# A change to a kernel

A Trainium2 kernel in raw Bass. Each change is traced through the code before it is run; then its result is given, and at the end why.

## The inputs

From the reference program:

~~~python
D_MODEL = 1024
BATCH = 1
SEQ = 1024
DEPTH = 1
SSD_HEADS = 8
SSD_HEAD_DIM = 64
SSD_INNER = SSD_HEADS * SSD_HEAD_DIM
SSD_GROUPS = 2
SSD_STATE = 128
SSD_CONV = 4
SSD_CHUNK = 128
SSD_XBC = SSD_INNER + 2 * SSD_GROUPS * SSD_STATE
DT_MIN = 0.001
DT_MAX = 0.1
MLA_HEADS = 8
MLA_NOPE = 64
MLA_ROPE = 32
MLA_QK = MLA_NOPE + MLA_ROPE
MLA_V = 64
MLA_Q_RANK = 256
MLA_KV_RANK = 128
MLA_INNER = MLA_HEADS * MLA_V
ROPE_THETA = 10000.0
ATTN_BLOCK = 128
MAX_POS_OFFSET = 4096
D_MIX = SSD_INNER + MLA_INNER
IN_SPLITS = (SSD_INNER, SSD_XBC, SSD_HEADS, MLA_Q_RANK, MLA_KV_RANK, MLA_ROPE)
D_IN_PROJ = sum(IN_SPLITS)
MOE_GROUPS = 4
MOE_EXPERTS_PER_GROUP = 8
MOE_EXPERTS = MOE_GROUPS * MOE_EXPERTS_PER_GROUP
MOE_TOP_K = 2
MOE_FF = 256
N_MOD = 6
EPS = 1e-6
kernel_name = "hymba_ssd_mla_hmoe_block"
~~~

The reference program's inputs, by name, type and shape:

~~~text
x: float32 [1, 1024, 1024]
c: float32 [1, 1024]
positions: int32 [1, 1024]
ada_w: float32 [1, 1024, 6144]
ada_b: float32 [1, 6144]
pre_norm_mix: float32 [1, 1024]
post_norm_mix: float32 [1, 1024]
pre_norm_ffn: float32 [1, 1024]
post_norm_ffn: float32 [1, 1024]
w_in: float32 [1, 1024, 1960]
conv_w: float32 [1, 4, 1024]
conv_b: float32 [1, 1024]
dt_bias: float32 [1, 8]
a_log: float32 [1, 8]
d_skip: float32 [1, 8]
ssd_norm: float32 [1, 512]
q_norm: float32 [1, 256]
w_uq: float32 [1, 256, 8, 96]
kv_norm: float32 [1, 128]
w_ukv: float32 [1, 128, 8, 128]
mla_out_norm: float32 [1, 512]
w_out: float32 [1, 1024, 1024]
w_group_router: float32 [1, 1024, 4]
b_group_router: float32 [1, 4]
w_expert_router: float32 [1, 1024, 32]
b_expert_router: float32 [1, 4, 8]
w_gate: float32 [1, 32, 1024, 256]
w_up: float32 [1, 32, 1024, 256]
w_down: float32 [1, 32, 256, 1024]
~~~

## The kernel

This version passes the check below. Parts that the changes do not touch are left out, as marked.

~~~python
import math
from contextlib import ExitStack
import numpy as np
import concourse.bass as bass
from concourse import mybir
F32 = mybir.dt.float32
BF16 = mybir.dt.bfloat16
I32 = mybir.dt.int32
ALU = mybir.AluOpType
ACT = mybir.ActivationFunctionType
AX_X = mybir.AxisListType.X
P = 128
# ... lines 13 to 18 left out
def hybrid_block(nc, x, c, positions, ada_w, ada_b, pre_norm_mix, post_norm_mix, pre_norm_ffn,
# ... lines 20 to 22 left out
    _, T, D = x.shape
    NT = T // P
    KC = D // P
    H = dt_bias.shape[1]
    TAPS, CH = conv_w.shape[1:]
    NCT = CH // P
    IN_SSD = ssd_norm.shape[1]
# ... lines 30 to 32 left out
    RQ, MH, QK = w_uq.shape[1:]
    RKV = w_ukv.shape[1]
# ... lines 35 to 37 left out
    ROPE = QK - NOPE
    HR = ROPE // 2
    QC = RQ // P
    REST = H + RQ + RKV + ROPE
    NG, EPG = b_expert_router.shape[1:]
# ... lines 43 to 46 left out
    HALF = 512
    NH2 = T // HALF
    SCALE = QK ** -0.5
    ctx = ExitStack()
    with ctx:
# ... lines 52 to 54 left out
        def keep(name, shape, dt=F32):
            n = int(np.prod(shape[1:])) * (2 if dt == BF16 else 4)
            t = nc.alloc_sbuf_tensor_at(name, shape, dt, offset=at[0])
            at[0] += (n + 31) // 32 * 32
            return t
        ident = keep("ident", [P, P])
        ones = keep("ones", [P, P])
# ... lines 62 to 67 left out
        G1 = keep("G1", [P, D])
        A2 = keep("A2", [P, D])
# ... lines 70 to 79 stand in the diff
        conv_col = keep("conv_col", [P, (TAPS + 1) * NCT])
        pos_i = keep("pos_i", [NT, P], I32)
        pos_f = keep("pos_f", [NT, P])
        pos_col = keep("pos_col", [P, NT])
# ... lines 84 to 90 left out
        assert at[0] - FRONT >= 4 * D
        dtb = keep("dtb", [P, H])
        a_row = keep("a_row", [P, H])
        dsk = keep("dsk", [P, H])
        qn_col = keep("qn_col", [P, QC])
        kvn_col = keep("kvn_col", [P, 1])
        minus_half = keep("minus_half", [P, NT])
# ... lines 98 to 104 stand in the diff
        row_inv = keep("row_inv", [P, 2, NT // 2, 2])
        HT = P // 2
# ... lines 107 to 117 left out
        def place(name, off, shape, dt=F32):
            return nc.alloc_sbuf_tensor_at(name, shape, dt, offset=REGION + off)
        W_IN_B = KC * w_in.shape[2] * 4
        R_A = 0
        R_HT = W_IN_B
        R_X = R_HT + KC * T * 4
        R_Z = R_X + (NCT * (T + PAD) * 4 + 31) // 32 * 32
        R_U = R_Z + NT * IN_SSD * 4
# ... lines 126 to 140 stand in the diff
        ada_row = place("ada_row", R_U, [1, 2 * D])
        uq_nope = place("uq_nope", R_S + 8192, [P, QC, MH, NOPE])
        uq_pe = place("uq_pe", R_S + 12288, [P, QC, MH, ROPE])
        uk_nope = place("uk_nope", R_S, [P, MH, NOPE])
        uv_w = place("uv_w", R_S + 2048, [P, MH, V])
# ... lines 146 to 189 left out
        before = front("before", 2176, [P, NT, E])
# ... lines 191 to 234 left out
        PS = ctx.enter_context(nc.psum_tensor("PS", [P, 8, HALF], F32))
        BANK = [PS[:, i, :] for i in range(8)]
        def on_pe(t):
            return sum(1 for v in PE_TILES if v < t)
        def pe_sum(t):
            n = PE_TILES.index(t) % 4 * 2
# ... lines 241 to 247 stand in the diff
            kpeT_done kpe_act kpe_dve kpe_copied pad_zeroed qpe_done qpeT_done qpe_act qpe_dve v_done v_read
            qk_done max_done exp_done pT_done pT_dve pT_act pv_done inv_done o_copied oT_done o_read dt_pos dt_exp a_exp adt_done cums_done cums_read cums_exp ssd_xT ssd_cb ssd_rows
# ... lines 250 to 263 stand in the diff
            kpeT_done kpe_act kpe_dve kpe_copied pad_zeroed qpe_done qpeT_done qpe_act qpe_dve v_done v_read w_up_loaded trig_done c_sq_done angle_done""".split()
        S.update({new: S[old] for new, old in zip(LATE, EARLY, strict=False)})
        assert len(LATE) <= len(EARLY)
        block_in = nc.Block()
        block = block_in.__enter__()
# ... lines 269 to 286 stand in the diff
        GROUPS = UNITS // (2 * QUAD)
        QPE = MH * ROPE
# ... lines 289 to 301 left out
        def _(sp):
            def load_ada(n):
                part, k = n // KC, n % KC
# ... lines 305 to 339 stand in the diff
                sp.dma_start(uq_pe[:, k, :, :], uq_v[:, k, :, NOPE:]).then_inc(S["w_up_loaded"], 16)
            sp.dma_start(uk_nope[:, :, :], w_ukv[0][:, :, 0:NOPE]).then_inc(S["w_up_loaded"], 16)
# ... lines 342 to 344 left out
            sp.dma_start(w_r[:, :, 0:NG], w_group_router[0].rearrange("(p k) n -> p k n", k=KC)).then_inc(S["w_r_loaded"], 16)
            sp.dma_start(w_r[:, :, NG:], w_expert_router[0].rearrange("(p k) n -> p k n", k=KC)).then_inc(S["w_r_loaded"], 16)
        pool_steps = [0]
        def inverse_root(pool, q, t, ready, value, n=1, done="rstd_done"):
            pool.wait_ge(ready, value)
            pool_steps[0] += 1
            pool.tensor_scalar(rstd[:, q:q + n, t], stat[:, q:q + n, t], EPS, None, ALU.add).then_inc(S["pool_step"], 1)
            pool.wait_ge(S["pool_step"], pool_steps[0])
# ... lines 353 to 355 left out
        def _(pool):
            def link(ins):
                pool_steps[0] += 1
                ins.then_inc(S["pool_step"], 1)
                pool.wait_ge(S["pool_step"], pool_steps[0])
# ... lines 361 to 383 left out
            for t_, v_ in ((G1, post_norm_mix), (A2, pre_norm_ffn), (G2, post_norm_ffn)):
                pool.dma_start(t_[:, :], rows(v_[0])).then_inc(S["rows_loaded"], 16)
# ... lines 386 to 395 left out
            pool.wait_ge(S["kpe_act"], NH2)
            pool.wait_ge(S["kpe_dve"], NH2)
# ... lines 398 to 418 left out
            pool.wait_ge(S["a_exp"], 1)
            link(pool.tensor_tensor(f(adt), f(dt_all), a_row[:, :].unsqueeze(1).to_broadcast([P, NT, H]), ALU.mult))
# ... lines 421 to 441 stand in the diff
                act.wait_ge(S[f"x_loaded{t}"], 16)
                if t:
                    act.wait_ge(S["sq_done"], t)
                act.activation(junk[:, :], x_in[t][:, :], ACT.Square, scale=D ** -0.5,
                               accum_out=stat[:, 0, t:t + 1]).then_inc(S["sq_done"], 1)
            def raw_half(t):
                act.wait_ge(S["xT_done"], t + 1)
                act.activation(hT[:, 0:KC // 2, t * P:(t + 1) * P], BANK[t % 2 * 2].rearrange("p (k n) -> p k n", n=P), ACT.Copy)\
                    .then_inc(S["hT_act"], 1)
            def hT_half(t):
                act.wait_ge(S["xT_done"], t + 1)
                for k in range(KC // 2):
                    last = act.activation(hT[:, k, t * P:(t + 1) * P], BANK[t % 2 * 2][:, k * P:(k + 1) * P],
                                          ACT.Identity, scale=A1[:, k:k + 1], bias=B1[:, k:k + 1])
                last.then_inc(S["hT_act"], 1)
            def unit_of(n):
                hh, ct = n // NCT, n % NCT
                act.wait_ge(S["unit_done"], n + 1)
                act.activation(xbc[:, ct, PAD + hh * HALF:PAD + (hh + 1) * HALF], BANK[4 + n % 4][:, :],
                               ACT.Copy).then_inc(S["unit_act"], 1)
            for t in range(FIRST):
                mean_square(t)
            for t in range(FIRST):
                raw_half(t)
            act.wait_ge(S["mod1_ready"], 1)
            act.wait_ge(S["hT_act"], FIRST)
            act.wait_ge(S["hT_dve"], FIRST)
# ... lines 469 to 474 stand in the diff
            hT_half(5)
            unit_of(0)
            hT_half(6)
            hT_half(7)
# ... lines 479 to 483 left out
            def latent_T(t):
                act.wait_ge(S["cT_done"], t + 1)
                cols, b = slice(t * P, (t + 1) * P), latent_bank(t)
                for k in range(QC):
                    act.activation(cT[:, k, cols], BANK[b][:, k * P:(k + 1) * P], ACT.Copy, scale=qn_col[:, k:k + 1])
                act.activation(cT[:, QC, cols], BANK[b][:, QC * P:RKC * P], ACT.Copy,
                               scale=kvn_col[:, :]).then_inc(S["cT_read"], 1)
            for t in range(NT):
# ... lines 492 to 494 left out
                act.activation(zs[:, t, :], BANK[t % 2][:, 0:IN_SSD], ACT.Silu).then_inc(S["z_read"], 1)
# ... lines 496 to 506 left out
            for hh in range(NH2):
                half = slice(hh * HALF, (hh + 1) * HALF)
# ... lines 509 to 534 left out
            act.activation(a_row[:, :], a_row[:, :], ACT.Exp).then_inc(S["a_exp"], 1)
            for st in range(UNITS + 1):
# ... lines 537 to 550 left out
                if st >= 1 and unit(st - 1)[1] >= QUAD:
# ... lines 552 to 555 left out
                    act.activation(probsT[g % 4][:, HALF:n], BANK[5][:, 0:n - HALF], ACT.Copy).then_inc(S["pT_act"], 1)
        step_dve = [0]
        @block.vector
        def _(dve):
            step = step_dve
            def mark(ins):
                step[0] += 1
                ins.then_inc(S["dve_step"], 1)
                return step[0]
            def link(ins):
                dve.wait_ge(S["dve_step"], mark(ins))
# ... lines 567 to 570 left out
            def raw_half(t):
                dve.wait_ge(S["xT_done"], t + 1)
                dve.tensor_copy(hT[:, KC // 2:, t * P:(t + 1) * P], BANK[t % 2 * 2 + 1].rearrange("p (k n) -> p k n", n=P))\
                    .then_inc(S["hT_dve"], 1)
            def ada_chunk(n):
                part, k = n // KC, n % KC
# ... lines 577 to 584 stand in the diff
                                                   ALU.mult, ALU.add)
                ins.then_inc(S["ada_step"], 1)
                if k < KC - 1:
                    dve.wait_ge(S["ada_step"], n + 1)
# ... lines 589 to 591 left out
            raw_half(1)
            normed(2)
# ... lines 594 to 619 stand in the diff
                    last = dve.tensor_scalar(hT[:, k, t * P:(t + 1) * P],
                                             BANK[t % 2 * 2 + 1][:, (k - KC // 2) * P:(k - KC // 2 + 1) * P],
                                             A1[:, k:k + 1], B1[:, k:k + 1], ALU.mult, ALU.add)
# ... lines 623 to 630 stand in the diff
            wide = [P, NT, HR]
            link(dve.tensor_tensor(ang[:, :, :], inv_freq[:, :].unsqueeze(1).to_broadcast(wide),
                                   pos_col[:, :].unsqueeze(2).to_broadcast(wide), ALU.mult))
# ... lines 634 to 642 left out
            def add_bias_row(part):
                dve.wait_ge(S["ada_step"], (part + 1) * KC)
                dve.wait_ge(S["ada_row_loaded"], 16 * part)
                dve.tensor_tensor(acc[0:1, :], acc[0:1, :], ada_row[0:1, :], ALU.add).then_inc(S["acc_ready"], 1)
            def mod_rows(part):
                dve.wait_ge(S["rows_loaded"], 48)
                first, second = ((G1, B2), (A2, G2))[part - 1]
# ... lines 650 to 656 stand in the diff
                        ins = dve.scalar_tensor_tensor(o, b, 1.0, o, ALU.add, ALU.mult)
# ... lines 658 to 665 stand in the diff
                hh, ct = n // NCT, n % NCT
                if n % 2:
                    dve.wait_ge(S["unit_done"], n + 1)
                    dve.tensor_copy(xbc[:, ct, PAD + hh * HALF:PAD + (hh + 1) * HALF], BANK[4 + n % 4][:, :])\
                        .then_inc(S["unit_dve"], 1)
                    for _ in range(2):
                        ada_chunk(done)
                        done += 1
                        if done % KC == 0:
                            add_bias_row(done // KC - 1)
# ... lines 676 to 682 stand in the diff
                    dve.wait_ge(S["conv_silu"], ct - 1)
                if ct == 0:
                    dve.wait_ge(S["unit_act"], NH2 * NCT // 2)
                w = lambda j: conv_col[:, j * NCT + ct:j * NCT + ct + 1]
                o = conv_tmp[ct % 2][:, :]
                link(dve.tensor_scalar(o, xbc[:, ct, PAD:], w(PAD), conv_col[:, TAPS * NCT + ct:TAPS * NCT + ct + 1],
# ... lines 689 to 694 left out
            def latent(t):
                dve.wait_ge(S["rstd_done"], NT + t + 1)
                cols = slice(t * P, (t + 1) * P)
# ... lines 698 to 701 left out
            for t in range(NT):
                dve.wait_ge(S["rest_done"], t + 1)
                dve.tensor_copy(dt_raw[:, t, :], BANK[6 + t % 2][:, 0:H])
                dve.tensor_copy(u2[:, t, :], BANK[6 + t % 2][:, H:REST]).then_inc(S["rest_read"], 1)
# ... lines 706 to 736 left out
            for hh in range(NH2):
                half = slice(hh * HALF, (hh + 1) * HALF)
                for p in range(PAIRS):
                    dve.wait_ge(S["kn_done"], hh * PAIRS + p + 1)
                    dve.tensor_copy(kT[2 * p + 1][nope_rows(1), half], BANK[2 + p][nope_rows(1), :]).then_inc(S["kn_dve"], 1)
# ... lines 742 to 754 left out
                if hh == NH2 - 1:
                    dve.wait_ge(S["fold_pe"], 1)
                    dve.tensor_copy(modc[:, :], BANK[4][:, 0:2 * KC]).then_inc(S["fold_dve"], 1)
# ... lines 758 to 763 left out
            for st in range(UNITS + 5):
# ... lines 765 to 769 left out
                if st == 0:
                    dve.wait_ge(S["fold_pe"], 2)
                    dve.wait_ge(S["fold_dve"], 1)
                    dve.tensor_tensor(rb_row[:, :], BANK[5][:, 0:NG + E], rb_row[:, :], ALU.add).then_inc(S["fold_dve"], 1)
# ... lines 774 to 796 left out
        def _(pe):
            pe.wait_ge(S["masks_made"], 1)
            def x_T(t):
                pe.wait_ge(S["xn_done"], t + 1)
                if t >= 2:
# ... lines 802 to 837 stand in the diff
                for q in range(4):
                    b = 2 + q % 2
                    if (part - 1) * 4 + q >= 2:
# ... lines 841 to 869 stand in the diff
                pe.wait_ge(S["cn_done"], t + 1)
                if t >= NT - 2:
                    pe.wait_ge(S["z_read"], NT)
                elif t >= 2:
                    pe.wait_ge(S["cT_read"], t - 1)
                for k in range(RKC):
                    last = pe.transpose(BANK[latent_bank(t)][:, k * P:(k + 1) * P], c_n[:, k, t * P:(t + 1) * P], ident[:, :])
                last.then_inc(S["cT_done"], 1)
            pe.wait_ge(S["win_rest_loaded"], 32)
# ... lines 879 to 886 stand in the diff
                    pe.wait_ge(S["rest_read"], t - 1)
                elif t == 0:
# ... lines 889 to 895 stand in the diff
                    mod_sum(2)
# ... lines 897 to 899 left out
            pe.wait_ge(S["mod_rows_ready"], 4 * (PARTS - 1))
# ... lines 901 to 919 left out
            def router_row():
                pe.wait_ge(S["v_read"], NT)
                pe.wait_ge(S["w_r_loaded"], 32)
# ... lines 923 to 973 left out
            pe.wait_ge(S["kpe_act"], NH2)
            pe.wait_ge(S["kpe_dve"], NH2)
# ... lines 976 to 982 left out
            for st in range(UNITS + 5):
                if st < UNITS:
# ... lines 985 to 992 left out
                    for c0 in range(0, (i + 1) * P, HALF):
                        c1 = min(c0 + HALF, (i + 1) * P)
# ... lines 995 to 1011 left out
                if 2 <= st <= UNITS + 1 and st % 2:
                    g = st - 2
                    p, i, _ = unit(g)
# ... lines 1015 to 1065 left out
        with nc.Block() as block:
            @block.sync
            def _(sp):
# ... lines 1069 to 1096 left out
                sp.wait_ge(S["lg_done"], NT)
# ... lines 1098 to 1133 left out
            def _(pool):
# ... lines 1135 to 1173 left out
                pool.wait_ge(S["idx_read"], 1)
# ... lines 1175 to 1199 left out
            def _(pe):
# ... lines 1201 to 1203 left out
                pe.matmul(BANK[7][:, 0:NH], ones[:, :], adt_f, start=True, stop=True).then_inc(S["cums_done"], 1)
# ... lines 1205 to 1256 left out
                def cat_T_of(t):
# ... lines 1258 to 1261 left out
                    if t >= 3:
                        pe.wait_ge(S["lg_read"], t - 2)
# ... lines 1264 to 1280 left out
                def h2_T_of(t):
# ... lines 1282 to 1284 left out
                    if t:
                        pe.wait_ge(S["lg_read"], t)
# ... lines 1287 to 1289 left out
                def route(t):
                    pe.wait_ge(S["h2T_act"], t + 1)
                    pe.wait_ge(S["h2T_dve"], t + 1)
                    for k in range(KC):
                        last = pe.matmul(BANK[4][:, 0:NG + E], h2_T[:, k, :], w_r[:, k, :], start=(k == 0), stop=(k == KC - 1))
                    last.then_inc(S["lg_done"], 1)
# ... lines 1296 to 1328 left out
                pe.wait_ge(S["rt_both"], NT - 1)
                pe.matmul(BANK[1][:, 0:(NT - 1) * E], tri_lt[:, :], both[:, 0:NT - 1, :].rearrange("p t e -> p (t e)"), start=True, stop=False)
                pe.matmul(BANK[1][:, 0:(NT - 1) * E], ones[:, :], before[:, 0:NT - 1, :].rearrange("p t e -> p (t e)"), start=False, stop=True)\
                    .then_inc(S["rank_early"], 1)
                h2_T_of(NT - 1)
                route(NT - 1)
                pe.wait_ge(S["rt_both"], NT)
# ... lines 1336 to 1338 left out
                pe.matmul(BANK[3][:, 0:E], ones[:, :], before[:, NT - 1, :], start=False, stop=True).then_inc(S["ranks_done"], 1)
                for j in range(2):
                    pe.wait_ge(S["slots_done"], j + 1)
# ... lines 1342 to 1345 left out
                last.then_inc(S["idx_done"], 1)
# ... lines 1347 to 1370 left out
                def hidden_T(n):
                    if n:
                        pe.wait_ge(S["th_read"], FC * n)
                    for k in range(FC):
                        pe.wait_ge(S["hid_done"], FC * n + k + 1)
                        pe.transpose(BANK[HID_BANK[k]][:, 0:P], hid[n % 2][:, k, :], ident[:, :]).then_inc(S["th_done"], 1)
# ... lines 1377 to 1422 left out
            def _(act):
# ... lines 1424 to 1454 left out
                def out_square(t):
# ... lines 1456 to 1459 left out
                    act.activation(junk[:, :], PS[:, 6:8, :].rearrange("p a n -> p (a n)"),
                                   ACT.Square, scale=D ** -0.5, accum_out=stat[:, 5, t:t + 1]).then_inc(S["yo_sq"], 1)
# ... lines 1462 to 1467 left out
                def h2T_half(t):
                    act.wait_ge(S["h2T_done"], t + 1)
                    if t:
                        act.wait_ge(S["lg_done"], t)
                    act.activation(h2_T[:, 0:KC // 2, :], BANK[4].rearrange("p (k n) -> p k n", n=P), ACT.Copy)\
                        .then_inc(S["h2T_act"], 1)
# ... lines 1474 to 1493 left out
                act.wait_ge(S["route_act"], 1)
                act.activation(g_ex[:, :, :], g_ex[:, :, :], ACT.Exp).then_inc(S["router_exp"], 1)
                act.wait_ge(S["route_act"], 2)
                act.activation(e2[:, :], e2[:, :], ACT.Exp).then_inc(S["router_exp"], 1)
# ... lines 1498 to 1510 left out
                def y_of(n):
# ... lines 1512 to 1515 left out
                    act.activation(y_e[b][:, 0:HALF], BANK[5], ACT.Copy).then_inc(S["ye_act"], 1)
# ... lines 1517 to 1525 left out
                def nearer_down(n, w):
                    if n:
                        act.wait_ge(S["dn_done"], n)
                    act.activation(near_dn[0][:, :], w[:, 2 * KC * FF + 0 * D:2 * KC * FF + 1 * D], ACT.Copy).then_inc(S["near_dn_act"], 1)
# ... lines 1530 to 1552 left out
                for t in range(NT):
                    if t + 1 < NT and t + 1 not in PE_TILES:
                        scaled(t + 1)
                    if t in PE_TILES:
                        act.wait_ge(S["ysum_pe"], PE_TILES.index(t) + 1)
# ... lines 1558 to 1564 left out
            def _(dve):
                def link(ins):
                    step_dve[0] += 1
                    ins.then_inc(S["dve_step"], 1)
                    dve.wait_ge(S["dve_step"], step_dve[0])
# ... lines 1570 to 1588 left out
                def cb_of(ch):
                    dve.wait_ge(S["ssd_b"], ch + 1)
                    dve.tensor_tensor(cb[ch % 2][:, :, :], BANK[1][:, G * P:2 * G * P].rearrange("p (g l) -> p g l", g=G),
                                      tri[:, :].unsqueeze(1).to_broadcast([P, G, P]), ALU.mult).then_inc(S["ssd_cbm"], 1)
# ... lines 1593 to 1761 left out
                        dve.tensor_scalar(rev[:, :], iota_row[:, 0:E], -1.0, 64.0, ALU.mult, ALU.add).then_inc(S["rev_made"], 1)
# ... lines 1763 to 1775 left out
                dve.tensor_tensor(g_ex[:, :, :], logits[:, :, 0:NG], wide(g_max, NG), ALU.subtract).then_inc(S["route_act"], 1)
                dve.tensor_tensor(e2[:, :], m2[:, :], m1[:, :], ALU.subtract).then_inc(S["route_act"], 1)
# ... lines 1778 to 1802 left out
                dve.tensor_scalar(idx_i[:, :], dst_i[:, :], 1, None, ALU.logical_shift_right).then_inc(S["idx_read"], 1)
# ... lines 1804 to 1900 left out
def kernel(**inputs):
# ... lines 1902 to 1911 left out
    shape = inputs["x"].shape
# ... lines 1913 to 1916 left out
~~~

## The check

Each version is built for the chip and then run in the instruction-level simulator with its race detector on. The run must end, and the outputs must be finite and agree with the reference within bounds. A version can fail by a data race, a semaphore race, a deadlock, NaN or inf, wrong values, a read of memory that it has not written, or a refusal by the build. The simulator fills memory that was never written with NaN and refuses most reads of bytes that still belong to an earlier tile. The race detector takes semaphore waits and drains, with what follows from them, as order. Queue order serves between TensorE's matmuls and transposes, except in the row-tile case below; on another engine it does not order a compute instruction's write after an earlier compute instruction's read, whatever the distance. It also counts as data races, when nothing orders them, two engines on one PSUM bank and 32-partition quadrant, reads included; two matmuls from different row tiles of one tiling mode into one bank and quadrant; and two Pool instructions in which different Q7 cores both read or both write the same 16 partitions, the cores being counted from each operand's start partition. A wait on an engine's compute instruction covers its earlier compute instructions. Most reads of SBUF or PSUM bytes last written under another tensor's name are refused, padding included.

## Change 1, to the kernel above

~~~diff
--- before.py
+++ after.py
@@ -70,10 +70,9 @@
         B2 = keep("B2", [P, D])
         G2 = keep("G2", [P, D])
         A1 = keep("A1", [P, KC])
-        B1 = keep("B1", [P, KC])
         c_col = keep("c_col", [P, KC])
         c_act = keep("c_act", [P, KC])
-        pre1_col = keep("pre1_col", [P, KC])
+        first_col = keep("first_col", [P, 3 * KC])
         cat_gain = keep("cat_gain", [P, KC])
         FRONT = at[0]
         conv_rows = keep("conv_rows", [(TAPS + 1) * NCT, P])
@@ -98,7 +97,6 @@
         stat = keep("stat", [P, 8, NT])
         rstd = keep("rstd", [P, 8, NT])
         modc = keep("modc", [P, 2 * KC])
-        b1_col = keep("b1_col", [P, 2, KC])
         rb_row = keep("rb_row", [P, NG + E])
         row_max = keep("row_max", [P, 2])
         row_sum = keep("row_sum", [P, 2, NT // 2, 2])
@@ -126,15 +124,20 @@
         LAT = REST - H
         R_S = R_U + NT * LAT * 4
         R_END = R_S + 24576
-        w_in_sb = place("w_in_sb", R_A, [P, KC, w_in.shape[2]])
+        w_x = place("w_x", R_A, [P, KC, CH])
+        w_z = place("w_z", R_A + KC * CH * 4, [P, KC, IN_SSD])
+        w_rest = place("w_rest", R_A + KC * (CH + IN_SSD) * 4, [P, KC, REST])
         hT = place("hT", R_HT, [P, KC, T])
         xbc = place("xbc", R_X, [P, NCT, T + PAD])
         zs = place("zs", R_Z, [P, NT, IN_SSD])
         u2 = place("u2", R_U, [P, NT, LAT])
         x_in = [place(f"x_in{i}", R_Z + 4096 * i if i < 7 else R_S + 16384, [P, D]) for i in range(NT)]
         acc = place("acc", R_S, [P, 2 * D])
-        mod_rows4 = place("mod_rows4", R_S, [P, HALF])
-        ada_first = [place(f"ada_first{i}", R_X + 8192 * i, [P, 2 * D]) for i in range(4)]
+        KH = KC // 2
+        mod_rows4 = [place(f"mod_rows4{h}", R_S + 1024 * h, [P, D // 4]) for h in range(2)]
+        first_rows = place("first_rows", R_S + 2048, [3 * KC, P])
+        FIRST_OFF = [R_X + 8192 * i for i in range(4)] + [R_A + KC * CH * 4 + 8192 * i for i in range(3)] + [R_S + 8192]
+        ada_first = [place(f"ada_first{i}", o, [P, 2, 2, D // 2]) for i, o in enumerate(FIRST_OFF)]
         ada_later = [place(f"ada_later{i}", R_S + 8192 * (i + 1), [P, 2 * D]) for i in range(2)]
         conv_tmp = [place(f"conv_tmp{i}", R_S + 16384 + 4096 * i, [P, T]) for i in range(2)]
         junk = place("junk", R_END, [P, D])
@@ -241,7 +244,8 @@
             return PS[:, n:n + 2, :].rearrange("p a n -> p (a n)")
         NAMES = """c_loaded small_loaded masks_made x_loaded0 x_loaded1 x_loaded2 x_loaded3 x_loaded4 x_loaded5 x_loaded6 x_loaded7
             win_x_loaded0 win_x_loaded1 win_x_loaded2 win_x_loaded3 win_rest_loaded ada_loaded0 ada_loaded1 hs_act hs_dve
-            ada_loaded2 ada_loaded3 ada_row_loaded rows_loaded c_ready ada_step acc_ready mod1_ready mod_rows_ready
+            first_loaded0 first_loaded1 first_loaded2 first_loaded3 first_loaded4 first_loaded5 first_loaded6 first_loaded7
+            first_copied first_turned first_small ada_row_loaded rows_loaded c_ready ada_step acc_ready mod1_ready mod_rows_ready
             mod_summed sq_done rstd_done xn_done xT_done hT_act hT_dve unit_done unit_act unit_dve z_done z_read
             rest_done rest_read conv_done conv_silu consts_T consts_read angle_done trig_done c_sq_done
             w_up_loaded kpe_step kpe_spread cn_done cT_done cT_read rope_step kn_done kn_act kn_dve qn_done qn_act qn_dve
@@ -250,14 +254,14 @@
             ssd_diag ssd_off ssd_state ssd_cbm ssd_arg ssd_xd ssd_xsk ssd_m ssd_y1 ssd_prev ssd_b ssd_exp
             ssd_xds ssd_prevd ssd_y ssd_offr fold_pe fold_dve w_out_loaded ssd_ysum y_sq_done cat_done catT_done catT_act catT_dve yo_done
             yo_sq y_out x_res_loaded0 x_res_loaded1 x2_done x2_sq h2_half h2_done h2_stored0 h2_stored1 h2T_done
-            h2T_act h2T_dve lg_done lg_read w_r_loaded router_exp rt_both ranks_done slots_done idx_done
-            idx_read route_act w_loaded0 w_loaded1 w_loaded2 w_loaded3 w_loaded4 w_loaded5 pool_step dve_step""".split()
+            h2T_act h2T_dve lg_done lg_read w_r_loaded rt_both w_loaded0 w_loaded1 w_loaded2 w_loaded3 w_loaded4 w_loaded5 pool_step dve_step""".split()
         S = {n: sem(n) for n in NAMES}
         LATE = """tx_done tx_act tx_dve gu_done silu_done hid_done th_done th_read dn_done ye_act ye_dve ye_stored0
             ye_stored1 w_ready w_here tx_half x2_stored0 x2_stored1 x2_back near_gu_act near_gu_dve near_dn_act near_dn_dve pair_step pairs_made xg_loaded0 xg_loaded1 ya_scaled ysum_done ysum_sq o_scaled o_done o_stored yg_loaded0 yg_loaded1 yg_loaded2
             yg_loaded3 yg_loaded4 yg_loaded5 yg_loaded6 yg_loaded7 moe_stored w_diag ysum_pe
-            rstd_y rstd_yo rstd_x2 rank_early rev_made""".split()
-        EARLY = """x_loaded0 x_loaded1 win_x_loaded0 win_rest_loaded ada_loaded0 ada_loaded1 ada_loaded2 ada_row_loaded
+            rstd_y rstd_yo rstd_x2 rank_early rev_made router_exp route_act ranks_done slots_done idx_done idx_read""".split()
+        EARLY = """x_loaded0 x_loaded1 win_x_loaded0 win_rest_loaded ada_loaded0 ada_loaded1 first_loaded2 ada_row_loaded
+            first_loaded0 first_loaded1 first_loaded3 first_loaded4 first_loaded5 first_loaded6 first_loaded7 first_copied first_turned
             c_ready ada_step acc_ready mod1_ready mod_rows_ready mod_summed sq_done xn_done xT_done hT_act
             hT_dve unit_done unit_act unit_dve z_done z_read rest_done rest_read conv_done conv_silu consts_T
             consts_read kpe_step kpe_spread cn_done cT_done cT_read rope_step kn_done kn_act kn_dve qn_done qn_act qn_dve
@@ -269,18 +273,19 @@
         ROW0 = 2 * D
         PARTS = ada_w.shape[2] // ROW0
         ada_v = ada_w[0].rearrange("(p k) n -> p k n", k=KC)
-        win_v = w_in[0].rearrange("(p k) n -> p k n", k=KC)
+        first_v = ada_w[0][:, 0:ROW0].rearrange("(p k) (s h f) -> p k s h f", k=KC, s=2, h=2)
+        win_v = w_in[0].rearrange("(k p) n -> p k n", p=P)
         XC0, XC1 = IN_SSD, IN_SSD + CH
         col = lambda v: v[0].rearrange("(p k) -> p k", k=v.shape[1] // P)
         rows = lambda v, n=P: v.partition_broadcast(n)
         def ada_place(n):
-            if n < KC:
-                return ada_first[n % 4], n % 4, n // 4 + 1
-            return ada_later[n % 2], n % 2, KC // 4 + (n - KC) // 2 + 1
-        SMALL = 14
+            return ada_later[n % 2], n % 2, (n - KC) // 2 + 1
+        SMALL = 12
         FIRST = HALF // P
-        SCALE_ACT = (1, 3, 5)
-        SCALE_DVE = tuple(k for k in range(KC) if k not in SCALE_ACT)
+        SCALE_ACT = (1,)
+        SCALE_DVE = [tuple(k for k in range(h * KH, (h + 1) * KH) if k not in SCALE_ACT) for h in range(2)]
+        BY_DVE = SCALE_DVE[0] + SCALE_DVE[1]
+        B1 = modc
         PAIRS = MH // 2
         UNITS = PAIRS * NT * 2
         QUAD = NT // 2
@@ -305,35 +310,41 @@
                 buf, i, _ = ada_place(n)
                 if n >= KC + 2:
                     sp.wait_ge(S["ada_step"], n - 1)
-                elif 4 <= n < KC:
-                    sp.wait_ge(S["ada_step"], n - 3)
                 sp.dma_start(buf[:, :], ada_v[:, k, part * ROW0:(part + 1) * ROW0]).then_inc(S[f"ada_loaded{i}"], 16)
             def load_x(t):
                 sp.dma_start(x_in[t][:, :], x[0, t * P:(t + 1) * P, :]).then_inc(S[f"x_loaded{t}"], 16)
+            def load_first(h, i):
+                n = 4 * h + i
+                for s_ in range(2):
+                    sp.dma_start(ada_first[n][:, :, s_, :], first_v[:, 2 * i:2 * i + 2, s_, h, :]).then_inc(S[f"first_loaded{n}"], 16)
             def load_win_x(i):
-                c0, c1 = XC0 + i * CH // 4, XC0 + (i + 1) * CH // 4
-                sp.dma_start(w_in_sb[:, :, c0:c1], win_v[:, :, c0:c1]).then_inc(S[f"win_x_loaded{i}"], 16)
+                c0, c1 = i * CH // 4, (i + 1) * CH // 4
+                sp.dma_start(w_x[:, :, c0:c1], win_v[:, :, XC0 + c0:XC0 + c1]).then_inc(S[f"win_x_loaded{i}"], 16)
             sp.dma_start(c_col[:, :], col(c)).then_inc(S["c_loaded"], 16)
             for t in range(FIRST):
                 load_x(t)
-            for n in range(KC):
-                load_ada(n)
+            for i in range(4):
+                load_first(0, i)
             load_win_x(0)
+            load_win_x(1)
+            for i in range(4):
+                load_first(1, i)
             for t in range(FIRST, NT):
                 load_x(t)
-            for i in range(1, 4):
+            for i in range(2, 4):
                 load_win_x(i)
-            sp.dma_start(w_in_sb[:, :, 0:XC0], win_v[:, :, 0:XC0]).then_inc(S["win_rest_loaded"], 16)
-            sp.dma_start(w_in_sb[:, :, XC1:], win_v[:, :, XC1:]).then_inc(S["win_rest_loaded"], 16)
+            sp.wait_ge(S["ada_step"], KC)
+            sp.dma_start(w_z[:, :, :], win_v[:, :, 0:XC0]).then_inc(S["win_rest_loaded"], 16)
+            sp.dma_start(w_rest[:, :, :], win_v[:, :, XC1:]).then_inc(S["win_rest_loaded"], 16)
             sp.wait_ge(S["xT_done"], NT)
             for n in range(KC, PARTS * KC):
                 if n % KC == 0:
                     if n // KC == 2:
-                        sp.wait_ge(S["acc_ready"], 2)
+                        sp.wait_ge(S["acc_ready"], 1)
                     sp.dma_start(ada_row[0:1, :], ada_b[0:1, n // KC * ROW0:(n // KC + 1) * ROW0])\
                         .then_inc(S["ada_row_loaded"], 16)
                 load_ada(n)
-            sp.wait_ge(S["mod_summed"], 4 * (PARTS - 1) + 1)
+            sp.wait_ge(S["mod_summed"], 4 * (PARTS - 1))
             uq_v = w_uq[0].rearrange("(p k) h d -> p k h d", k=QC)
             for k in range(QC):
                 sp.dma_start(uq_nope[:, k, :, :], uq_v[:, k, :, 0:NOPE]).then_inc(S["w_up_loaded"], 16)
@@ -421,21 +432,8 @@
             pool.tensor_scalar(f(adt), f(adt), -1.0, None, ALU.mult).then_inc(S["adt_done"], 1)
         @block.scalar
         def _(act):
-            act.dma_start(pre1_col[:, :], col(pre_norm_mix)).then_inc(S["small_loaded"], 16)
-            half = P // 2
-            act.dma_start(cat_gain[0:half, :], ssd_norm[0].rearrange("(p k) -> p k", k=KC)).then_inc(S["small_loaded"], 16)
-            act.dma_start(cat_gain[half:P, :], mla_out_norm[0].rearrange("(p k) -> p k", k=KC)).then_inc(S["small_loaded"], 16)
-            act.dma_start(conv_rows[0:TAPS * NCT, :], conv_w[0].rearrange("j (n p) -> (j n) p", p=P)).then_inc(S["small_loaded"], 16)
-            act.dma_start(conv_rows[TAPS * NCT:, :], conv_b[0].rearrange("(n p) -> n p", p=P)).then_inc(S["small_loaded"], 16)
-            act.dma_start(pos_i[:, :], positions[0].rearrange("(n p) -> n p", p=P)).then_inc(S["small_loaded"], 16)
-            act.dma_start(dtb[:, :], rows(dt_bias[0])).then_inc(S["small_loaded"], 16)
-            act.dma_start(a_row[:, :], rows(a_log[0])).then_inc(S["small_loaded"], 16)
-            act.dma_start(dsk[:, :], rows(d_skip[0])).then_inc(S["small_loaded"], 16)
-            act.dma_start(qn_col[:, :], col(q_norm)).then_inc(S["small_loaded"], 16)
-            act.dma_start(kvn_col[:, :], col(kv_norm)).then_inc(S["small_loaded"], 16)
-            act.dma_start(b1_col[:, :, :], ada_b[0, 0:ROW0].rearrange("(s p k) -> p s k", s=2, k=KC)).then_inc(S["small_loaded"], 16)
-            act.dma_start(rb_row[:, 0:NG], rows(b_group_router[0])).then_inc(S["small_loaded"], 16)
-            act.dma_start(rb_row[:, NG:], rows(b_expert_router[0].rearrange("g e -> (g e)"))).then_inc(S["small_loaded"], 16)
+            act.dma_start(first_rows[0:2 * KC, :], ada_b[0, 0:ROW0].rearrange("(n p) -> n p", p=P)).then_inc(S["first_small"], 16)
+            act.dma_start(first_rows[2 * KC:, :], pre_norm_mix[0].rearrange("(n p) -> n p", p=P)).then_inc(S["first_small"], 16)
             act.wait_ge(S["c_loaded"], 16)
             act.activation(c_act[:, :], c_col[:, :], ACT.Silu).then_inc(S["c_ready"], 1)
             def mean_square(t):
@@ -469,6 +467,19 @@
             for k in SCALE_ACT:
                 act.activation(hT[:, k, 0:HALF], hT[:, k, 0:HALF], ACT.Identity, scale=A1[:, k:k + 1], bias=B1[:, k:k + 1])\
                     .then_inc(S["hs_act"], 1)
+            half = P // 2
+            act.dma_start(cat_gain[0:half, :], ssd_norm[0].rearrange("(p k) -> p k", k=KC)).then_inc(S["small_loaded"], 16)
+            act.dma_start(cat_gain[half:P, :], mla_out_norm[0].rearrange("(p k) -> p k", k=KC)).then_inc(S["small_loaded"], 16)
+            act.dma_start(conv_rows[0:TAPS * NCT, :], conv_w[0].rearrange("j (n p) -> (j n) p", p=P)).then_inc(S["small_loaded"], 16)
+            act.dma_start(conv_rows[TAPS * NCT:, :], conv_b[0].rearrange("(n p) -> n p", p=P)).then_inc(S["small_loaded"], 16)
+            act.dma_start(pos_i[:, :], positions[0].rearrange("(n p) -> n p", p=P)).then_inc(S["small_loaded"], 16)
+            act.dma_start(dtb[:, :], rows(dt_bias[0])).then_inc(S["small_loaded"], 16)
+            act.dma_start(a_row[:, :], rows(a_log[0])).then_inc(S["small_loaded"], 16)
+            act.dma_start(dsk[:, :], rows(d_skip[0])).then_inc(S["small_loaded"], 16)
+            act.dma_start(qn_col[:, :], col(q_norm)).then_inc(S["small_loaded"], 16)
+            act.dma_start(kvn_col[:, :], col(kv_norm)).then_inc(S["small_loaded"], 16)
+            act.dma_start(rb_row[:, 0:NG], rows(b_group_router[0])).then_inc(S["small_loaded"], 16)
+            act.dma_start(rb_row[:, NG:], rows(b_expert_router[0].rearrange("g e -> (g e)"))).then_inc(S["small_loaded"], 16)
             for t in range(FIRST, NT):
                 mean_square(t)
             hT_half(4)
@@ -577,8 +588,8 @@
                 buf, i, loads = ada_place(n)
                 dve.wait_ge(S[f"ada_loaded{i}"], 16 * loads)
                 if k == 0:
-                    if part:
-                        dve.wait_ge(S["mod_summed"], 4 * part - 3)
+                    if part > 1:
+                        dve.wait_ge(S["mod_summed"], 4 * (part - 1))
                     ins = dve.tensor_scalar(acc[:, :], buf[:, :], c_act[:, 0:1], None, ALU.mult)
                 else:
                     ins = dve.scalar_tensor_tensor(acc[:, :], buf[:, :], c_act[:, k:k + 1], acc[:, :],
@@ -594,26 +605,31 @@
             normed(3)
             raw_half(2)
             raw_half(3)
+            dve.wait_ge(S["first_turned"], 1)
+            dve.tensor_copy(first_col[:, :], BANK[7][:, 0:3 * KC]).then_inc(S["consts_T"], 1)
+            dve.wait_ge(S["consts_T"], 1)
+            dve.wait_ge(S["hT_act"], FIRST)
+            dve.wait_ge(S["hT_dve"], FIRST)
+            def first_scaled(h):
+                dve.wait_ge(S["ada_step"], KH * (h + 1))
+                dve.tensor_copy(mod_rows4[h][:, :], BANK[4 * (1 - h)][:, 0:D // 4]).then_inc(S["first_copied"], 1)
+                halves = lambda v: v.rearrange("p (s h q b) -> p s h q b", s=2, h=2, q=2)[:, :, h, :, :]
+                ks = slice(h * KH, (h + 1) * KH)
+                dve.wait_ge(S["first_turned"], h + 2)
+                link(dve.tensor_tensor(halves(modc[:, :]),
+                                       BANK[5 - 4 * h][:, 0:2 * P].rearrange("p (b s q j) -> p s q b j", b=2, s=2, q=2)[:, :, :, :, 0],
+                                       halves(first_col[:, 0:2 * KC]), ALU.add))
+                dve.scalar_tensor_tensor(A1[:, ks], modc[:, KC + h * KH:KC + (h + 1) * KH], 1.0,
+                                         first_col[:, 2 * KC + h * KH:2 * KC + (h + 1) * KH], ALU.add, ALU.mult)\
+                    .then_inc(S["mod1_ready"], 1)
+                dve.wait_ge(S["mod1_ready"], h + 1)
+                for k in SCALE_DVE[h]:
+                    dve.tensor_scalar(hT[:, k, 0:HALF], hT[:, k, 0:HALF], A1[:, k:k + 1], B1[:, k:k + 1], ALU.mult, ALU.add)\
+                        .then_inc(S["hs_dve"], 1)
+            first_scaled(0)
+            first_scaled(1)
             dve.wait_ge(S["small_loaded"], 16 * SMALL)
             dve.tensor_copy(pos_f[:, :], pos_i[:, :]).then_inc(S["consts_T"], 1)
-            dve.wait_ge(S["ada_step"], KC)
-            dve.tensor_copy(mod_rows4[:, :], BANK[4]).then_inc(S["acc_ready"], 1)
-            dve.wait_ge(S["mod_summed"], 1)
-            link(dve.tensor_tensor(modc[:, :].rearrange("p (r k) -> p r k", k=KC // 2),
-                                   BANK[5].rearrange("p (k r j) -> p r k j", k=KC // 2, r=4)[:, :, :, 0],
-                                   b1_col[:, :, :].rearrange("p s (g k) -> p (s g) k", g=2), ALU.add))
-            dve.tensor_copy(B1[:, :], modc[:, 0:KC])
-            dve.scalar_tensor_tensor(A1[:, :], modc[:, KC:2 * KC], 1.0, pre1_col[:, :], ALU.add, ALU.mult)\
-                .then_inc(S["mod1_ready"], 1)
-            dve.wait_ge(S["mod1_ready"], 1)
-            dve.wait_ge(S["hT_act"], FIRST)
-            dve.wait_ge(S["hT_dve"], FIRST)
-            for k in SCALE_DVE:
-                dve.tensor_scalar(hT[:, k, 0:HALF], hT[:, k, 0:HALF], A1[:, k:k + 1], B1[:, k:k + 1], ALU.mult, ALU.add)\
-                    .then_inc(S["hs_dve"], 1)
-            dve.wait_ge(S["consts_T"], 2)
-            dve.tensor_copy(conv_col[:, :], BANK[7][:, 0:(TAPS + 1) * NCT])
-            dve.tensor_copy(pos_col[:, :], BANK[7][:, P:P + NT]).then_inc(S["consts_read"], 1)
             def hT_half(t):
                 dve.wait_ge(S["xT_done"], t + 1)
                 for k in range(KC // 2, KC):
@@ -623,8 +639,11 @@
                 last.then_inc(S["hT_dve"], 1)
             for t in range(FIRST, NT):
                 normed(t)
-            hT_half(4)
-            hT_half(5)
+            for t in range(FIRST, NT):
+                hT_half(t)
+            dve.wait_ge(S["consts_T"], 3)
+            dve.tensor_copy(conv_col[:, :], BANK[0][:, 0:(TAPS + 1) * NCT])
+            dve.tensor_copy(pos_col[:, :], BANK[0][:, P:P + NT]).then_inc(S["consts_read"], 1)
             dve.wait_ge(S["consts_read"], 1)
             turn1, turn2 = 6.28125, float(np.float32(int((2 * math.pi - 6.28125) * 2 ** 20) / 2 ** 20))
             turn3 = 2 * math.pi - turn1 - turn2
@@ -650,7 +669,7 @@
                 for q in range(4):
                     b = BANK[2 + q % 2]
                     o = (first if q < 2 else second)[:, q % 2 * HALF:(q % 2 + 1) * HALF]
-                    dve.wait_ge(S["mod_summed"], 4 * part - 3 + q + 1)
+                    dve.wait_ge(S["mod_summed"], 4 * (part - 1) + q + 1)
                     if part == 1 and q >= 2:
                         ins = dve.tensor_copy(o, b)
                     elif part == 2 and q < 2:
@@ -658,8 +677,6 @@
                     else:
                         ins = dve.tensor_tensor(o, b, o, ALU.mult)
                     ins.then_inc(S["mod_rows_ready"], 1)
-            hT_half(6)
-            hT_half(7)
             dve.memset(xbc[:, :, 0:PAD], 0.0)
             done = KC
             for n in range(NH2 * NCT):
@@ -676,7 +693,7 @@
                 if n == NCT:
                     mod_rows(1)
             dve.wait_ge(S["small_loaded"], 16 * SMALL)
-            dve.wait_ge(S["acc_ready"], PARTS)
+            dve.wait_ge(S["acc_ready"], PARTS - 1)
             assert NCT == NT
             def conv(ct):
                 if ct >= 2:
@@ -802,36 +819,42 @@
                     pe.wait_ge(S["hT_act"], t - 1)
                     pe.wait_ge(S["hT_dve"], t - 1)
                 for k in range(KC):
-                    last = pe.transpose(BANK[t % 2 * 2 + k // 4][:, k % 4 * P:(k % 4 + 1) * P], x_in[t][:, k::KC], ident[:, :])
+                    last = pe.transpose(BANK[t % 2 * 2 + k // 4][:, k % 4 * P:(k % 4 + 1) * P], x_in[t][:, k * P:(k + 1) * P], ident[:, :])
                 last.then_inc(S["xT_done"], 1)
-            def first_mod(k):
-                if k == 0:
+            def first_mod(h, i):
+                if h + i == 0:
                     pe.wait_ge(S["c_ready"], 1)
-                buf, i, loads = ada_place(k)
-                pe.wait_ge(S[f"ada_loaded{i}"], 16 * loads)
-                for r in range(4):
-                    cols = buf[:, r // 2 * D:(r // 2 + 1) * D].rearrange("c (p k) -> c k p", k=KC)[:, r % 2 * (KC // 2):(r % 2 + 1) * (KC // 2), :]
-                    last = pe.matmul(BANK[4][32 * r:32 * (r + 1), :], c_act[:, k:k + 1].to_broadcast([P, 32]), cols,
-                                     start=(k == 0), stop=(k == KC - 1))
+                pe.wait_ge(S[f"first_loaded{4 * h + i}"], 32)
+                for k in range(2):
+                    for r in range(4):
+                        last = pe.matmul(BANK[4 * (1 - h)][32 * r:32 * (r + 1), 0:D // 4],
+                                         c_act[:, 2 * i + k:2 * i + k + 1].to_broadcast([P, 32]),
+                                         ada_first[4 * h + i][:, k, r // 2, r % 2 * (D // 4):(r % 2 + 1) * (D // 4)],
+                                         start=(i + k == 0), stop=(i == KH - 1 and k == 1))
                 last.then_inc(S["ada_step"], 1)
+            def first_turn(h):
+                pe.wait_ge(S["first_copied"], h + 1)
+                for k in range(2):
+                    last = pe.transpose(BANK[5 - 4 * h][:, k * P:(k + 1) * P], mod_rows4[h][:, k * P:(k + 1) * P], ident[:, :])
+                last.then_inc(S["first_turned"], 1)
+            def warm(n):
+                for _ in range(n):
+                    pe.matmul(BANK[6][:, 0:P], ident[:, :], ones[:, :], start=True, stop=True)
             x_T(0)
             x_T(1)
-            first_mod(0)
+            first_mod(0, 0)
             x_T(2)
-            first_mod(1)
             x_T(3)
-            for k in range(2, KC):
-                first_mod(k)
-            pe.wait_ge(S["consts_T"], 1)
-            n = (TAPS + 1) * NCT
-            pe.transpose(BANK[7][:, 0:n], conv_rows[:, :], ident[0:n, 0:n])
-            pe.transpose(BANK[7][:, P:P + NT], pos_f[:, :], ident[0:NT, 0:NT]).then_inc(S["consts_T"], 1)
-            pe.wait_ge(S["acc_ready"], 1)
-            for k in range(KC // 2):
-                last = pe.transpose(BANK[5][:, k * P:(k + 1) * P], mod_rows4[:, k * P:(k + 1) * P], ident[:, :])
-            last.then_inc(S["mod_summed"], 1)
+            pe.wait_ge(S["first_small"], 32)
+            pe.transpose(BANK[7][:, 0:3 * KC], first_rows[:, :], ident[0:3 * KC, 0:3 * KC]).then_inc(S["first_turned"], 1)
+            for i in range(1, KH):
+                warm(4)
+                first_mod(0, i)
+            warm(2)
+            first_turn(0)
+            warm(5)
             def mod_sum(part):
-                pe.wait_ge(S["acc_ready"], part + 1)
+                pe.wait_ge(S["acc_ready"], part)
                 if part == 1:
                     pe.wait_ge(S["hT_act"], NT)
                     pe.wait_ge(S["hT_dve"], NT)
@@ -841,29 +864,48 @@
                         pe.wait_ge(S["mod_rows_ready"], (part - 1) * 4 + q - 1)
                     last = pe.matmul(BANK[b][:, :], ones[:, :], acc[:, q * HALF:(q + 1) * HALF], start=True, stop=True)
                     last.then_inc(S["mod_summed"], 1)
-            for n in range(NH2 * NCT):
+            def unit_part(n, k0, k1):
                 hh, ct = n // NCT, n % NCT
-                if n == 3:
-                    pe.wait_ge(S["consts_read"], 1)
-                if n < NCT and ct % 2 == 0:
+                if n < NCT and ct % 2 == 0 and k0 == 0:
                     pe.wait_ge(S[f"win_x_loaded{ct // 2}"], 16)
-                if n == NCT:
-                    pe.wait_ge(S["hT_act"], NT)
-                    pe.wait_ge(S["hT_dve"], NT)
-                if n >= 4:
-                    pe.wait_ge(S["unit_dve"] if n % 2 else S["unit_act"], n // 2 - 1)
-                for k in range(KC):
+                for k in range(k0, k1):
                     if n == 0:
                         if k in SCALE_ACT:
                             pe.wait_ge(S["hs_act"], SCALE_ACT.index(k) + 1)
                         else:
-                            pe.wait_ge(S["hs_dve"], SCALE_DVE.index(k) + 1)
-                    last = pe.matmul(BANK[4 + n % 4][:, :], w_in_sb[:, k, XC0 + ct * P:XC0 + (ct + 1) * P],
+                            pe.wait_ge(S["hs_dve"], BY_DVE.index(k) + 1)
+                    last = pe.matmul(BANK[4 + n % 4][:, :], w_x[:, k, ct * P:(ct + 1) * P],
                                      hT[:, k, hh * HALF:(hh + 1) * HALF], start=(k == 0), stop=(k == KC - 1))
-                last.then_inc(S["unit_done"], 1)
+                if k1 == KC:
+                    last.then_inc(S["unit_done"], 1)
+            unit_part(0, 0, KH)
+            unit_part(1, 0, KH)
+            first_mod(1, 0)
+            first_mod(1, 1)
+            unit_part(2, 0, KH)
+            first_mod(1, 2)
+            first_mod(1, 3)
+            unit_part(3, 0, KH // 2)
+            first_turn(1)
+            unit_part(3, KH // 2, KH)
+            for n in range(4):
+                unit_part(n, KH, KC)
                 if n < 2:
                     x_T(FIRST + 2 * n)
                     x_T(FIRST + 2 * n + 1)
+            for n in range(4, NH2 * NCT):
+                if n == 4:
+                    pe.wait_ge(S["hT_act"], NT - 1)
+                    pe.wait_ge(S["hT_dve"], NT - 1)
+                    pe.wait_ge(S["consts_T"], 2)
+                    m = (TAPS + 1) * NCT
+                    pe.transpose(BANK[0][:, 0:m], conv_rows[:, :], ident[0:m, 0:m])
+                    pe.transpose(BANK[0][:, P:P + NT], pos_f[:, :], ident[0:NT, 0:NT]).then_inc(S["consts_T"], 1)
+                if n == NCT:
+                    pe.wait_ge(S["hT_act"], NT)
+                    pe.wait_ge(S["hT_dve"], NT)
+                pe.wait_ge(S["unit_dve"] if n % 2 else S["unit_act"], n // 2 - 1)
+                unit_part(n, 0, KC)
                 if n == NCT:
                     mod_sum(1)
             def latent_T(t):
@@ -879,8 +921,10 @@
             for t in range(NT):
                 if t >= 2:
                     pe.wait_ge(S["z_read"], t - 1)
+                elif t == 0:
+                    pe.wait_ge(S["consts_read"], 1)
                 for k in range(KC):
-                    last = pe.matmul(BANK[t % 2][:, 0:IN_SSD], hT[:, k, t * P:(t + 1) * P], w_in_sb[:, k, 0:IN_SSD],
+                    last = pe.matmul(BANK[t % 2][:, 0:IN_SSD], hT[:, k, t * P:(t + 1) * P], w_z[:, k, :],
                                      start=(k == 0), stop=(k == KC - 1))
                 last.then_inc(S["z_done"], 1)
                 if t >= 2:
@@ -889,7 +933,7 @@
                     pe.wait_ge(S["unit_act"], NCT)
                     pe.wait_ge(S["unit_dve"], NCT)
                 for k in range(KC):
-                    last = pe.matmul(BANK[6 + t % 2][:, 0:REST], hT[:, k, t * P:(t + 1) * P], w_in_sb[:, k, XC1:],
+                    last = pe.matmul(BANK[6 + t % 2][:, 0:REST], hT[:, k, t * P:(t + 1) * P], w_rest[:, k, :],
                                      start=(k == 0), stop=(k == KC - 1))
                 last.then_inc(S["rest_done"], 1)
                 if t == 0:
~~~

### Trace

1. Hunks in order.
   - `keep`: B1, pre1_col and b1_col go; `first_col` [P,24] comes.
   - `place`: w_in_sb is split into w_x, w_z and w_rest; two mod_rows4, first_rows, and eight ada_first.
   - Semaphores: eleven first_* names come, ada_loaded2/3 go, six move to LATE, and EARLY grows.
   - Constants: win_v becomes "(k p)", SMALL is 12, SCALE_ACT is (1,), and B1 = modc.
   - SP: first loads, w_x quarters, a wait on ada_step, shifted acc_ready and mod_summed counts.
   - ACT: small DMAs move after the first scaling.
   - DVE: `first_scaled(h)`, later consts copy from BANK[0], shifted counts, hT_half moved.
   - PE: contiguous x_T, first_mod(h, i), first_turn, warm, unit_part, consts in BANK[0], new weight names.

2. Space. CH=1024, IN_SSD=512, REST=424, so the row is 1960 and W_IN_B=62720. w_x ends at 32768, w_z at 49152, w_rest at 62720. ada_first 4..6 run from 32768 to 57344, under w_z and w_rest. Those are loaded only after `sp.wait_ge(S["ada_step"], KC)`, the eighth first_mod. ada_first 0..3 take 32768 bytes of xbc's 32864. ada_first7 is R_S+8192..16384, below x_in7. mod_rows4 and first_rows end at R_S+2560. All are disjoint while live.

3. Is the feature order consistent? x_T takes `k * P:(k + 1) * P`, so hT[p,k] is feature 128k+p, and win_v matches. first_rows row s*8+k holds ada_b[s*1024+128k+p]; rows 16..23 hold pre_norm_mix. In first_mod, quadrant r holds s=r//2 and q=r%2, 256 columns of half h. Transposed block b puts feature 512h+256q+128b+p at column 128b+64s+32q+j. The read `(b s q j) -> p s q b j`, j=0, goes to modc column 8s+4h+2q+b, which is 8s+k. Shift is s=0 (B1=modc[:, 0:8]) and scale is s=1. The contraction uses c_act[:, 2i+k] with rows "(p k)" of ada_w, matching c_col.

4. Legality of that add: one PSUM input, one SBUF input, SBUF output, three free dims of size 2 each; s and q also merge (64 = 2*32). The Trainium skill's Vector scalar-operand page gives three-dimensional patterns for this layout and its PSUM page allows one PSUM tensor input. Both hold.

5. Loads. Each ada_first receives two DMAs, 32, and PE waits for 32. win_x_loaded0..3 each reach 16; ct//2 selects the 256-column quarter, and unit_part waits at k0==0. small_loaded has twelve DMAs left, matching SMALL.

6. Banks of the first half. first_mod(0) writes BANK[4] columns 0:256. Start comes at i+k==0 in each quadrant, and the Trainium skill's PSUM page has that clear only the quadrants written. DVE copies BANK[4] after ada_step 4 while PE is on warm in BANK[6]. first_turn(0) writes BANK[5] after first_copied 1. DVE reads BANK[5] after first_turned 2. Unit 0 into BANK[4] waits hs_dve 1, which follows those reads, so banks 4, 5 and 7 (first_col) are free.

7. Can first_mod(1,0) overwrite BANK[0] while ACT reads tile 2? unit_part(0,0,4) waited hs_act 1 and ACT scaled only after hT_act 4 and hT_dve 4. Closed. first_turn(1) in BANK[1] is covered the same way. x_T(4) rewrites banks 0 and 1 after unit_part(0,4,8), whose k=4 waits hs_dve 4 (BY_DVE = 0,2,3,4,5,6,7), after DVE's last read of both.

8. Open groups: units 0..3 hold banks 4..7 half accumulated while first_mod(1) uses bank 0 and the turn uses bank 1. Each start clears only its own bank. warm's BANK[6] result has no reader and precedes unit 2's start.

9. Does ACT read A1 or modc before they are ready? ACT waits mod1_ready 1 only, but uses k=1 and hT_half k=0..3, the columns of h=0. The h=1 step writes columns 4..7 and 12..15. DVE's k=4..7 follow mod1_ready 2. The late overwrite `modc[:, :], BANK[4]` waits fold_pe, behind PE's wait for hT_act 8.

10. Consts: consts_T goes 1 (first_col), 2 (pos_f), 3 (PE, after wait 2). At n=4 PE waits hT_act and hT_dve 7, so tile 6 has left BANK[0]. DVE reads after consts_T 3, and z at t=0 waits consts_read. Deadlock? DVE does hT_half(4..7) before waiting for 3; x_T(6) needs count 5, x_T(7) count 6; ACT's unit_of(0) needs unit_done 1, given before x_T(4). Unit 5 waits unit_dve 1, after DVE's consts. No cycle.

11. Later parts. done starts at 8 and reaches 16 at n=7, acc_ready 1; PE runs unit 8, then mod_sum(1), mod_summed 1..4. DVE mod_rows(1) waits 1..4; chunk 16 waits 4. The last chunk is at n=15, acc_ready 2; mod_sum(2) ends at 8; SP and conv wait 8 and 2. ada_later loads are (n-8)//2+1. The first acc write overlays mod_rows4 and first_rows, after first_turned 3. ada_step's PE increments end at 8, waited by DVE before its own.

12. Names. LATE counts 55, EARLY 66; the old names still aliased are a prefix of those aliased before. NAMES grows from 152 to 155, below 256; the runtime's share is not printed.

13. Unseen: the Pool lines that make `ones` and any early Pool wait on small_loaded are left out. warm reads `ones` behind masks_made, the only wait PE shows for it.

14. Forecast: no printed line fails. The riskiest new access is first_mod(1,0) writing BANK[0], closed by unit_part(0)'s hs_act wait behind hT_act 4. A pass is expected, with slight doubt over the unseen Pool lines.

Verdict before the run: it passes the check (chance of passing: 85 in 100).

### Result

The version passed the check. It also gave the right result on a Trainium2 chip.

## Why change 1 passed

A near version deadlocked:

~~~text
DeadlockException: Deadlock detected!
simulate(): machine quiescent with 70 timeline(s) still parked — deadlock:
  core 0 I-1156: parked on SemWait { wait: SyncWait { sync_type: semaphore, id: 154, ant_name: Some("consts_T"), wait_mode: sem_ge_imm, wait_value: Some(3), wait_reg: None }, receive_overhead_ns: 7 }
  core 0 I-2141: parked on SemWait { wait: SyncWait { sync_type: semaphore, id: 147, ant_name: Some("unit_dve"), wait_mode: sem_ge_imm, wait_value: Some(1), wait_reg: None }, receive_overhead_ns: 29 }
[cut]
~~~

From that version to this one:

~~~diff
--- before.py
+++ after.py
@@ -895,5 +895,5 @@
                     x_T(FIRST + 2 * n + 1)
             for n in range(4, NH2 * NCT):
-                if n == 6:
+                if n == 4:
                     pe.wait_ge(S["hT_act"], NT - 1)
                     pe.wait_ge(S["hT_dve"], NT - 1)
~~~

The tightest spot is the moved constants transpose. DVE now blocks on `dve.wait_ge(S["consts_T"], 3)` before its unit loop, and only that loop increments `unit_dve`. The third `consts_T` increment is the PE transpose into `BANK[0]`. In this version it sits under `if n == 4:`. PE reaches it after units 0 to 3, which need no `unit_dve`, and unit 4 itself waits on `unit_act`. Its own waits, `hT_act` and `hT_dve` at `NT - 1` = 7 and `consts_T` 2, are met by work that does not wait for `consts_T` 3: the raw halves of tiles 0 to 3 and `hT_half` of tiles 4 to 6 on ACT and on DVE, and the `pos_f` copy on DVE.

In the near version the same block stood under `if n == 6:`. PE first had to pass n = 5, where `5 // 2 - 1` = 1 demands `unit_dve` 1. DVE gives that only in its unit loop, behind `consts_T` 3. The message shows both halves: one timeline parked on `consts_T` 3 (by the code, DVE) and one on `unit_dve` 1 (by the code, PE at n = 5). The deciding rule comes from the code: each in-order queue must issue an increment before it blocks on something that depends on it.

The trace in hindsight. The forecast was right. Step 10 decided it: it ordered DVE's `consts_T` wait against "Unit 5 waits unit_dve 1, after DVE's consts", the same two waits on which the near version parked. Recounts agree: 155 semaphore names, 55 and 66 in the alias lists, 32864 bytes of `xbc`, `hs_dve` 4 at k = 4, and 16 ada chunks done at n = 7. Step 13 rested on left-out Pool lines, and step 12 left the runtime's semaphore share open. The passing simulator run settles the first; the correct chip run settles that the kernel built and ran with these semaphores.

To carry over. When a transpose feeding another engine moves later in a loop with lagged bank-reuse waits, compute the first iteration whose wait needs an increment that the consumer gives only after receiving the transpose, and check that the transpose is issued before it.
